# A change to a kernel

A Trainium2 kernel in Tile for eight cores. Each change is traced through the code before it is run; then its result is given, and at the end why.

## The inputs

From the reference program:

~~~python
D_MODEL = 1024
BATCH = 1
SEQ = 512
DEPTH = 2
GRID_W = 64
CTX_LEN = 256
FOUR_GROUPS = 4
FOUR_GC = D_MODEL // 8
FOUR_WIDTH = FOUR_GROUPS * FOUR_GC
NA_HEADS = 8
NA_HEAD_DIM = D_MODEL // 16
NA_WIDTH = NA_HEADS * NA_HEAD_DIM
NA_WIN_ROWS = 8
NA_WIN_COLS = 16
POOL_SIZES = (2, 4, 8, 16)
POOL_GC = D_MODEL // len(POOL_SIZES)
MLP_HIDDEN = 4 * D_MODEL
N_MOD = 6
RMS_EPS = 1e-6
N_EVEN = (DEPTH + 1) // 2
N_ODD = DEPTH // 2
kernel_name = "hybrid_fnet_natten_pool_dit_block"
_drawn_inputs = setup_float32
def setup_float32(seed: int = 0) -> dict:
    key = jax.random.key(0)
    ks = jax.random.split(key, 20)
    f32 = jnp.float32
    n = lambda k, s: jax.random.normal(k, s, f32)
    return {
        "x": n(ks[0], (BATCH, SEQ, D_MODEL)),
        "c": n(ks[1], (BATCH, D_MODEL)),
        "ctx": n(ks[2], (BATCH, CTX_LEN, D_MODEL)),
        "c_ctx": n(ks[3], (D_MODEL,)),
        "w_mod": n(ks[4], (DEPTH, D_MODEL, N_MOD * D_MODEL)) * D_MODEL ** -0.5,
        "b_mod": n(ks[5], (DEPTH, N_MOD * D_MODEL)) * 0.02,
        "norm1_g": 1.0 + 0.02 * n(ks[6], (DEPTH, D_MODEL)),
        "norm2_g": 1.0 + 0.02 * n(ks[7], (DEPTH, D_MODEL)),
        "w_in_even": n(ks[8], (N_EVEN, D_MODEL, FOUR_WIDTH + 3 * NA_WIDTH)) * D_MODEL ** -0.5,
        "w_four": n(ks[9], (N_EVEN, FOUR_GROUPS, FOUR_GC, FOUR_GC)) * FOUR_GC ** -0.5,
        "q_norm_g": 1.0 + 0.02 * n(ks[10], (N_EVEN, NA_HEAD_DIM)),
        "k_norm_g": 1.0 + 0.02 * n(ks[11], (N_EVEN, NA_HEAD_DIM)),
        "rpb": 0.1 * n(ks[12], (N_EVEN, NA_HEADS, 2 * NA_WIN_ROWS - 1, 2 * NA_WIN_COLS - 1)),
        "w_out_even": n(ks[13], (N_EVEN, FOUR_WIDTH + NA_WIDTH, D_MODEL)) * (FOUR_WIDTH + NA_WIDTH) ** -0.5,
        "w_pool": n(ks[14], (N_ODD, len(POOL_SIZES), POOL_GC, POOL_GC)) * POOL_GC ** -0.5,
        "pool_scale": 1.0 + 0.1 * n(ks[15], (N_ODD, D_MODEL)),
        "w_mlp1": n(ks[16], (DEPTH, D_MODEL, MLP_HIDDEN)) * D_MODEL ** -0.5,
        "w_mlp2": n(ks[17], (DEPTH, MLP_HIDDEN, D_MODEL)) * MLP_HIDDEN ** -0.5,
    }
def setup_float32(seed=0):
    import zlib
    import numpy as np
    out = dict(_drawn_inputs(seed))
    spreads = {}
    factors = {'norm1_g': 6.137, 'norm2_g': 2.75, 'q_norm_g': 8.0, 'k_norm_g': 8.0, 'rpb': 8.0}
    for name, (base, spread) in spreads.items():
        noise = np.random.default_rng([zlib.crc32(name.encode()), seed]).standard_normal(out[name].shape)
        drawn = base * np.exp(spread * noise) if base else spread * noise
        out[name] = __import__('jax').numpy.asarray(drawn.astype(out[name].dtype))
    for name, factor in factors.items():
        out[name] = (out[name] * factor).astype(out[name].dtype)
    return out
def setup_inputs():
    return {k: jnp.asarray(v).astype(jnp.bfloat16) for k, v in setup_float32(0).items()}
~~~

## The kernel

This version passes the check below. Parts that the changes do not touch are left out, as marked.

~~~python
import math
import numpy as np
import ml_dtypes
import concourse.bass as bass
from concourse import mybir
BF = mybir.dt.bfloat16
F32 = mybir.dt.float32
FH = mybir.dt.float16
AF = mybir.ActivationFunctionType
ALU = mybir.AluOpType
AX = mybir.AxisListType
GROUPS = [list(range(8))]
# ... lines 13 to 28 left out
def _tables():
# ... lines 30 to 37 left out
    cc = np.cos(angc) / math.sqrt(128.0)
    sc = -np.sin(angc) / math.sqrt(128.0)
    dftc = np.stack([cc, sc], 1)
    ident = np.eye(128)
# ... lines 42 to 48 left out
    pm = np.zeros((8, 80, 4, 64))
# ... lines 50 to 74 left out
def _body(tc, nc, ins, outs, tables, sb, dr, pp, pw):
# ... lines 76 to 79 left out
    V, A, PE, SP = nc.vector, nc.scalar, nc.tensor, nc.sync
    def T(name, shape, dt=BF, tag=None):
        return sb.tile(shape, dt, name=name, tag=tag or name)
    def PS(name, shape=(128, 512), dt=F32):
        return pp.tile(list(shape), dt, name=name, tag="ps")
    def gate(load, behind):
        tc.add_manual_dep(load.ins, behind.ins.name,
                          mybir.DependencyInfo(mybir.DependencyClass.Sync, mybir.DependencyReason.DATA), reason="load order")
# ... lines 88 to 91 left out
    wm = [T("wm0", [128, 6144], tag="wm0"), T("wm1", [128, 5120], tag="wm1")]
    A.dma_start(out=wm[0][:, 0:1024], in_=ins["w_mod"][0, :, 0:1024])
    A.dma_start(out=cc2[:, 0:1], in_=ins["c"].rearrange("a p -> p a"))
    A.dma_start(out=cc2[:, 1:2], in_=ins["c_ctx"].rearrange("(p a) -> p a", a=1))
    A.dma_start(out=xe[64:96, :], in_=ins["ctx"][0])
    SP.dma_start(out=xe[0:64, :], in_=ins["x"][0, bass.ds(pid * 64, 64), :])
    small = T("small", [128, 528])
    SP.dma_start(out=small[:, 0:144], in_=small_d[:, 0:144])
    SP.dma_start(out=wm[0][:, 1024:2048], in_=ins["w_mod"][0, :, 1024:2048])
# ... lines 101 to 103 left out
    rows = T("rows", [96, 128])
# ... lines 105 to 114 left out
        SP.dma_start(out=w_x[:, :, 128 + 64 * s:192 + 64 * s],
                     in_=win[:, bass.ds(pid * 64 + (512 + 512 * s), 64)].rearrange("(k p) f -> p k f", p=128))
    def load_f(h):
        wf = win[:, bass.ds(pid2 * 128, 128)].rearrange("(k p) f -> p k f", p=128)
        SP.dma_start(out=w_x[:, 4 * h:4 * h + 4, 0:128], in_=wf[:, 4 * h:4 * h + 4])
    load_f(0)
    ident = small[:, 0:128]
# ... lines 122 to 130 left out
    def warm(n, src=None):
        wps = wbank[0]
        src = wsrc[:] if src is None else src
        m = src.shape[-1]
        for _ in range(n):
            PE.matmul(wps[:, 0:m], lhsT=src[:, 0:128], rhs=src, start=True, stop=True)
# ... lines 137 to 139 left out
    PIECES = ((0, 0, 4), (0, 4, 4), (1, 0, 2), (1, 2, 2), (1, 4, 2), (1, 6, 2))
    sendM = [T(f"sendM0_{q}", [128, 8, n, 40], tag=f"sendM{q}") for q, (_, _, n) in enumerate(PIECES)]
    for s_, (h, _, _) in zip(sendM, PIECES):
        if h == 0:
            V.memset(s_[:, 7, :, 0:8], 0.0)
        else:
            V.memset(s_[:, 0, :, 32:40], 0.0)
# ... lines 147 to 153 left out
    class Exchanges:
        def __init__(self, cc):
            self.cc, self.n = cc, 0
        def send(self, recv, dst, src, **pattern):
            sem = self.cc.sems[self.n]
            self.n += 1
            inc = self.cc.remote_dma_broadcast_einops(dst, src, remote_sem=sem, **pattern)
            return sem, inc, recv
        def gather(self, recv, dst, src):
            return self.send(recv, dst, src, repeat="R p f -> S p R f")
        def scatter(self, recv, dst, src):
            return self.send(recv, dst, src, rearrange="R p S f -> S p R f")
        def wait(self, sent):
            self.cc.wait_inc(sent[0], sent[1], acquire=[sent[2]])
    def exchanges(recvs):
        return tc.collective(replica_groups=GROUPS, shared_outs=[r_[:] for r_ in recvs], sems=len(recvs))
# ... lines 170 to 174 left out
    A.activation(out=sg[:], in_=cc2[:], func=AF.Exp, scale=-1.0)
    V.tensor_scalar(out=sg[:], in0=sg[:], scalar1=1.0, scalar2=None, op0=ALU.add)
    V.reciprocal(out=sg[:], in_=sg[:])
    V.scalar_tensor_tensor(out=junk2[:], in0=xe[:, 512:1024], scalar=1.0, in1=xe[:, 512:1024], op0=ALU.mult,
                           op1=ALU.mult, accum_out=ssx[:, 1:2])
    V.tensor_tensor(out=sg[:], in0=sg[:], in1=cc2[:], op=ALU.mult)
    sc2 = T("sc2", [128, 4])
    V.tensor_copy(out=sc2[:, 0:2], in_=sg[:])
    V.tensor_tensor(out=sc2[:, 2:4], in0=sg[:], in1=sc2[:, 0:2], op=ALU.subtract)
    A.activation(out=junk[:], in_=xe[:, 0:512], func=AF.Square, accum_out=ssx[:, 0:1])
    V.tensor_tensor(out=rsx[:], in0=ssx[:, 0:1], in1=ssx[:, 1:2], op=ALU.add)
    A.activation(out=rsx[:], in_=rsx[:], func=AF.Ln, scale=1.0 / 1024, bias=1e-6)
    A.activation(out=rsx[:], in_=rsx[:], func=AF.Exp, scale=-0.5)
    V.tensor_copy(out=identh[:], in_=ident)
    warm(9)
    pflip = PS("pflip", [8, 248])
    PE.matmul(pflip[:], lhsT=flip, rhs=rpv[:], start=True, stop=True)
    A.activation(out=rpw[:].rearrange("r (d k) -> r d k", k=8)[:, 16:47, :],
                 in_=pflip[:].rearrange("r (k d) -> r d k", k=8), func=AF.Copy)
    psa = PS("psa", [128, 16, 4])
    for j in range(16):
        PE.matmul(psa[:, j, :], lhsT=wm[0][:, j * 128:(j + 1) * 128], rhs=sc2[:], start=True, stop=True)
    sendA = T("sendA", [128, 16, 2], F32)
    xn = T("xn", [96, 1024], FH)
    for q in range(2):
        V.tensor_scalar(out=xn[:, q * 512:(q + 1) * 512], in0=xe[:, q * 512:(q + 1) * 512], scalar1=rsx[:, 0:1],
                        scalar2=None, op0=ALU.mult)
    V.tensor_copy(out=sendA[:], in_=psa[:, :, 0:2])
    V.tensor_tensor(out=sendA[:], in0=sendA[:], in1=psa[:, :, 2:4], op=ALU.add)
    warm(1)
# ... lines 205 to 207 left out
    with exchanges([recvA, recvX[0], recvX[1], recvC]) as cc:
        ex = Exchanges(cc)
        a = ex.gather(recvA[:], recvA[:], sendA[:].rearrange("p a b -> p (a b)"))
        pxn = [PS(f"pxn{q}", [128, 4, 96], FH) for q in range(2)]
# ... lines 212 to 215 left out
        A.activation(out=sendX[0][:], in_=pxn[0][:, :, 0:64], func=AF.Copy)
        V.tensor_copy(out=sendX[1][:], in_=pxn[1][:, :, 0:64])
        A.activation(out=sendC[:, 0:4, :], in_=pxn[0][:, :, 64:96], func=AF.Copy)
        sent_x = V.tensor_copy(out=sendC[:, 4:8, :], in_=pxn[1][:, :, 64:96])
        xs = [ex.gather(d_[:], d_[:].rearrange("p r k t -> p r (k t)"), s_[:].rearrange("p k t -> p (k t)"))
              for d_, s_ in ((recvX[0], sendX[0]), (recvX[1], sendX[1]), (recvC, sendC))]
        for s_ in [a] + xs:
            ex.wait(s_)
    bcol = T("bcol", [128, 96], F32)
    pst = PS("pst", [128, 96], BF)
    PE.transpose(pst[:], rows[:], ident[0:96, 0:96])
    A.activation(out=bcol[:], in_=pst[:], func=AF.Copy)
    gcol = T("gcol", [128, 40], F32)
    pst1 = PS("pst1", [128, 16], BF)
    PE.transpose(pst1[:], gains[:], ident[0:16, 0:16])
    A.activation(out=gcol[:, 0:16], in_=pst1[:], func=AF.Copy)
    warm(11)
    scr = dr.tile([8, 504], BF, name="scr")
    SP.dma_start(out=scr[:], in_=rpw[:])
    modA = T("modA", [128, 32], F32)
    got_a = V.tensor_reduce(out=modA[:], in_=recvA[:].rearrange("p r f -> p f r"), axis=AX.X, op=ALU.add)
    s0 = scr[:]
    braw = T("braw", [128, 384])
    for hh in range(2):
        src = bass.AP(tensor=s0.tensor, offset=s0.offset + (15 - 8 * hh) * 8, ap=[[504, 8], [-8, 8], [1, 384]])
        load = SP.dma_start(out=braw[hh * 64:(hh + 1) * 64], in_=src)
        if hh == 0:
            gate(load, got_a)
    SP.dma_start(out=small[:, 144:528], in_=small_d[:, 144:528])
    load_f(1)
    wfo = T("wfo", [128, 64])
    SP.dma_start(out=wfo[:], in_=ins["w_four"][0, 0])
    dft = T("dft", [128, 4, 2, 256])
    SP.dma_start(out=dft[:].rearrange("p a b c -> p (a b c)"), in_=dft_d[:, :])
    w_o = T("w_o", [128, 8, 1024])
    def load_wo(h, half):
        wo = ins["w_out_even"][0][half * 512:(half + 1) * 512, h * 512:(h + 1) * 512]
        return SP.dma_start(out=w_o[half * 64:(half + 1) * 64, :, h * 512:(h + 1) * 512],
                            in_=wo.rearrange("(r p) d -> p r d", p=64))
    SP.dma_start(out=wm[0][:, 2048:3584], in_=ins["w_mod"][0, :, 2048:3584])
    SP.dma_start(out=wm[0][:, 3584:5120], in_=ins["w_mod"][0, :, 3584:5120])
    gains2 = T("gains2", [24, 128])
    SP.dma_start(out=gains2[0:16, :], in_=ins["norm2_g"].rearrange("l (k p) -> (l k) p", p=128))
    SP.dma_start(out=gains2[16:24, :], in_=ins["pool_scale"].rearrange("l (k p) -> (l k) p", p=128))
# ... lines 260 to 262 left out
    pl = SP.snap((pid * 64 + 504) % 512)
    pr = SP.snap((pid * 64 + 64) % 512)
    SP.dma_start(out=xr[8:72, :], in_=ins["x"][0, bass.ds(pid * 64, 64), :])
    SP.dma_start(out=xr[72:80, :], in_=ins["x"][0, bass.ds(pl, 8), :])
    SP.dma_start(out=xr[0:8, :], in_=ins["x"][0, bass.ds(pr, 8), :])
# ... lines 268 to 270 left out
    V.tensor_tensor(out=mA, in0=mA, in1=bcol[:, 0:16].unsqueeze(2).to_broadcast([128, 16, 2]), op=ALU.add)
    gsA = T("gsA", [128, 8, 2], F32)
    V.scalar_tensor_tensor(out=gsA[:], in0=mA[:, 8:16, :], scalar=1.0,
                           in1=gcol[:, 0:8].unsqueeze(2).to_broadcast([128, 8, 2]), op0=ALU.add, op1=ALU.mult)
# ... lines 275 to 277 left out
    def scale_wx(ks, c0, c1):
        for k in ks:
            V.tensor_scalar(out=wxh[:, k, c0:c1], in0=w_x[:, k, c0:c1], scalar1=gsA[:, k, 0:1], scalar2=None, op0=ALU.mult)
    scale_wx(range(4), 128, 320)
    V.tensor_copy(out=shA[:, :, :, 0], in_=mA[:, 0:8, :])
    V.tensor_tensor(out=shA[:, :, :, 1], in0=mA[:, 0:8, :], in1=shA[:, :, :, 0], op=ALU.subtract)
    scale_wx(range(4, 8), 128, 320)
    for k in range(8):
        A.activation(out=wch[:, k, :], in_=w_x[:, k, 192:320], func=AF.Copy, scale=gsA[:, k, 1:2])
# ... lines 287 to 302 left out
    pqk = [PS(f"pqk{h}", [128, 256]) for h in range(2)]
    hs = [slice(0, 256), slice(256, 512)]
    def proj(dst, cols, ks, h=None):
        for k in ks:
            r_ = xk(k) if h is None else xk(k)[:, 4 * h:4 * h + 4]
            PE.matmul(dst[:], lhsT=wxh[:, k, cols], rhs=r_, start=k == 0, stop=k == 7)
# ... lines 309 to 311 left out
    pbx = PS("pbx")
    def shift_bias(i, c0, m, s):
        for k in range(8):
            PE.matmul(pbx[0:m, 2 * i:2 * i + 2], lhsT=w_x[:, k, c0:c0 + m], rhs=shA[:, k, s, :], start=k == 0, stop=k == 7)
    def keep_bias(i, m=128):
        V.tensor_reduce(out=bx[0:m, i:i + 1], in_=pbx[0:m, 2 * i:2 * i + 2], axis=AX.X, op=ALU.add)
# ... lines 318 to 321 left out
    V.scalar_tensor_tensor(out=gqk[:], in0=qkg[:, 0:1], scalar=0.125, in1=qkg[:, 1:2], op0=ALU.mult, op1=ALU.mult)
# ... lines 323 to 327 left out
    pvx = PS("pvx", [64, 512])
    proj(pvx, slice(256, 320), range(1))
    for h in range(2):
        A.activation(out=sqq[:, hs[h]], in_=pqk[h][:], func=AF.Square, bias=bx[:, 0:1])
        V.tensor_scalar(out=qb[:, hs[h]], in0=pqk[h][0:64, :], scalar1=bx[0:64, 0:1], scalar2=gqk[:], op0=ALU.add,
                        op1=ALU.mult)
    for b in range(4):
        nc.gpsimd.tensor_tensor(
            out=bm[:, b, :].rearrange("p (g r i) -> p g r i", g=4, r=8),
            in0=braw[:, (128, 64, 64, 0)[b]:(384, 320, 320, 256)[b]].rearrange("p (g i r) -> p g r i", g=4, i=8),
            in1=maskc[:, b].unsqueeze(2).to_broadcast([128, 4, 8, 8]), op=ALU.add)
    v_all = T("v_all", [128, 8, 128])
    nc.gpsimd.memset(v_all[:, :, 0:64], 1.0)
    pss = [PS("pss0", [128, 256])]
    PE.matmul(pss[0][:], lhsT=blk[:], rhs=sqq[:, hs[0]], start=True, stop=True)
    pkc = PS("pkc", [128, 256])
    for k in range(8):
        PE.matmul(pkc[:], lhsT=wch[:, k, :], rhs=recvC[:, :, k, :], start=k == 0, stop=k == 7)
    pss.append(PS("pss1", [128, 256]))
    PE.matmul(pss[1][:], lhsT=blk[:], rhs=sqq[:, hs[1]], start=True, stop=True)
    def rsqrt(dst, src):
        A.activation(out=dst, in_=src, func=AF.Ln, scale=1.0 / 64, bias=1e-6)
        A.activation(out=dst, in_=dst, func=AF.Exp, scale=-0.5)
    def qk_out(h):
        V.tensor_tensor(out=qT[:, hs[h]], in0=qb[:, hs[h]], in1=rqk[0:64, hs[h]], op=ALU.mult)
        V.scalar_tensor_tensor(out=kT[:, hs[h]], in0=pqk[h][64:128, :], scalar=bx[64:128, 0:1], in1=rqk[64:128, hs[h]],
                               op0=ALU.add, op1=ALU.mult)
    rsqrt(rqk[:, hs[0]], pss[0][:])
    qk_out(0)
    A.activation(out=sqc[:], in_=pkc[0:64, :], func=AF.Square, bias=bx[0:64, 3:4])
# ... lines 358 to 362 left out
    V.tensor_scalar(out=vT[64:128, 0:256], in0=pkc[64:128, :], scalar1=bx[64:128, 3:4], scalar2=None, op0=ALU.add)
    proj(pvx, slice(256, 320), range(3, 8))
    qk_out(1)
    V.scalar_tensor_tensor(out=kcT[:], in0=pkc[0:64, :], scalar=bx[0:64, 3:4], in1=rkc[:], op0=ALU.add, op1=ALU.mult)
    A.activation(out=vT[0:64, :], in_=pvx[:], func=AF.Identity, bias=bx[0:64, 2:3])
# ... lines 368 to 370 left out
    V.tensor_copy(out=sgn[:], in_=sign)
# ... lines 372 to 374 left out
    def scores(b):
        g0 = WIN_G0[b]
        psS = PS(f"psS{b}")
        PE.matmul(psS[:, 0:256], lhsT=qT[:, b * 128:(b + 1) * 128], rhs=kT[:, g0 * 64:g0 * 64 + 256],
                  start=True, stop=False)
        PE.matmul(psS[:, 0:256], lhsT=ident, rhs=bm[:, b, :], start=False, stop=True)
        PE.matmul(psS[:, 256:512], lhsT=qT[:, b * 128:(b + 1) * 128], rhs=kcT[:], start=True, stop=True)
        return psS
    def soft(b, psS):
        V.tensor_reduce(out=mx[:, b:b + 1], in_=psS[:], axis=AX.X, op=ALU.max, negate=True)
        A.activation(out=P[b][:], in_=psS[:], func=AF.Exp, bias=mx[:, b:b + 1])
    def turn(b):
        pT = PS(f"pT{b}", [128, 4, 128], BF)
        if b in (0, 3):
            for j in range(2):
                PE.transpose(pT[:, j, :], P[b][:, j * 128:(j + 1) * 128], ident)
        else:
            PE.transpose(pT[64:128, 0, :], P[b][:, 0:64], ident)
            PE.transpose(pT[0:64, 0, :], P[b][:, 192:256], ident)
            PE.transpose(pT[:, 1, :], P[b][:, 64:192], ident)
        for j in range(2, 4):
            PE.transpose(pT[:, j, :], P[b][:, j * 128:(j + 1) * 128], ident)
        return pT
    def mix(po, b):
# ... lines 399 to 404 left out
        for i, (l_, r_) in enumerate(seq):
            PE.matmul(po[:, b % 2, :], lhsT=l_, rhs=PTs[b][:, r_, :], start=i == 0, stop=i == len(seq) - 1)
    rc = T("rc", [128, 4, 128], F32, tag="rqk")
    def divide(b, po):
        rv = rc[64:128, b:b + 2, :]
        A.activation(out=rv, in_=po[0:64], func=AF.Ln)
        A.activation(out=rv, in_=rv, func=AF.Exp, scale=-1.0)
        view = "p b (h r i) -> p r (b h) i"
        V.tensor_tensor(
            out=sendO[64:128, :, 8 + 16 * b:40 + 16 * b].rearrange("p r (h i) -> p r h i", i=8),
            in0=po[64:128].rearrange(view, h=2, r=8), in1=rv.rearrange(view, h=2, r=8), op=ALU.mult)
    def mods_part(l, m0, n, dst):
        psb = PS(f"psb{l}_{m0}", [128, n])
        c0 = m0 - 8 * l
        for j in range(n):
            PE.matmul(psb[:, j:j + 1], lhsT=wm[l][:, (c0 + j) * 128:(c0 + j + 1) * 128], rhs=sc2[:, 0:1],
                      start=True, stop=True)
        return A.activation(out=dst, in_=psb[:], func=AF.Copy)
    def mods_sum(recv, l, m0, n, name):
        mod = T(f"mod{name}", [128, n], F32)
        V.tensor_reduce(out=mod[:], in_=recv[:].rearrange("p r f -> p f r"), axis=AX.X, op=ALU.add)
        V.tensor_tensor(out=mod[:], in0=mod[:], in1=bcol[:, l * 48 + m0:l * 48 + m0 + n], op=ALU.add)
        return mod
    def gain(name, scale, g):
        t = T(name, [128, 8], F32)
        V.scalar_tensor_tensor(out=t[:], in0=scale, scalar=1.0, in1=g, op0=ALU.add, op1=ALU.mult)
# ... lines 431 to 439 left out
    pab = PS("pab", [128, 130])
# ... lines 441 to 443 left out
        PE.matmul(pab[:, 128:130], lhsT=w_x[:, k, 0:128], rhs=shA[:, k, 0, :], start=k == 0, stop=k == 7)
    V.tensor_reduce(out=bx[:, 1:2], in_=pab[:, 128:130], axis=AX.X, op=ALU.add)
    A.activation(out=ab[:], in_=pab[:, 0:128], func=AF.Copy)
    proj(pf, slice(0, 128), range(4))
    p3 = scores(3)
    soft(3, p3)
    proj(pf, slice(0, 128), range(4, 8))
    A.activation(out=fT[:], in_=pf[:], func=AF.Identity, bias=bx[:, 1:2])
    pv = PS("pv", [128, 4, 64], BF)
    pvc = PS("pvc", [128, 2, 64], BF)
    for b in range(4):
        PE.transpose(pv[:, b, :], vT[0:64, b * 128:(b + 1) * 128], ident[0:64, 0:64])
    for b in range(2):
        PE.transpose(pvc[:, b, :], vT[64:128, b * 128:(b + 1) * 128], ident[64:128, 64:128])
    A.activation(out=v_all[:, 0:4, 64:128], in_=pv[:], func=AF.Copy)
    V.tensor_copy(out=v_all[:, 4:6, 64:128], in_=pvc[:])
    t0 = turn(0)
    t1 = turn(1)
    V.tensor_copy(out=PTs[0][:], in_=t0[:])
    V.tensor_copy(out=PTs[1][:], in_=t1[:])
    V.tensor_copy(out=v_all[0:64, 6:8, 64:128], in_=v_all[0:64, 2:4, 64:128])
    V.tensor_copy(out=v_all[64:128, 6:8, 64:128], in_=v_all[64:128, 0:2, 64:128])
    pxa = [PS(f"pxa{h}", [128, 2, 2, 64]) for h in range(2)]
    for b in range(4):
        PE.matmul(pxa[b // 2][:, b % 2], lhsT=fT[:, b * 128:(b + 1) * 128], rhs=ab[:], start=True, stop=True)
    A.activation(out=xab[:, 0:2, :, 0:64], in_=pxa[0][:], func=AF.Copy)
    V.tensor_copy(out=xab[:, 2:4, :, 0:64], in_=pxa[1][:])
    o01 = PS("po01", [128, 2, 128])
    mix(o01, 0)
    mix(o01, 1)
    t2 = turn(2)
    t3 = turn(3)
    V.tensor_scalar(out=xab[:, :, :, 64:128], in0=xab[:, :, :, 0:64], scalar1=sgn[:], scalar2=None, op0=ALU.mult)
    V.tensor_copy(out=PTs[2][:], in_=t2[:])
    A.activation(out=PTs[3][:], in_=t3[:], func=AF.Copy)
    divide(0, o01)
    pfo = PS("pfo", [128, 256])
    def transform(bs):
        for b in bs:
            for s in range(2):
                PE.matmul(pfo[:], lhsT=xab[:, b, s, :], rhs=dft[:, b, s, :], start=(b == 0 and s == 0),
                          stop=(b == 3 and s == 1))
    transform((0, 1))
    o23 = PS("po23", [128, 2, 128])
    mix(o23, 2)
    mix(o23, 3)
    transform((2, 3))
    V.tensor_copy(out=sendO[0:64, 4:8, 8:72], in_=pfo[64:128, :].rearrange("p (s j) -> p s j", j=64))
    divide(2, o23)
    A.activation(out=sendO[0:64, 0:4, 8:72], in_=pfo[0:64, :].rearrange("p (s j) -> p s j", j=64), func=AF.Copy)
    mods_part(0, 16, 24, sendB[:])
    A.activation(out=sendO[:, 0:7, 0:8], in_=sendO[:, 1:8, 8:16], func=AF.Copy)
    sent_o = V.tensor_copy(out=sendO[:, 1:8, 72:80], in_=sendO[:, 0:7, 64:72])
    wbank[0] = pw.tile([128, 512], F32, name="wps2", tag="wps")
    recvB = T("recvB", [128, 8, 24], F32)
    recvO = T("recvO", [128, 8, 80])
    with exchanges([recvB, recvO]) as cc:
        ex = Exchanges(cc)
        b_ = ex.gather(recvB[:], recvB[:], sendB[:])
        o_ = ex.scatter(recvO[:], recvO[:], sendO[:])
        ex.wait(b_)
        ex.wait(o_)
    w1s_0 = T("w1s_0", [128, 8, 512], tag="w_x")
    w1s_1 = T("w1s_1", [128, 8, 512], tag="w_o")
    w1 = [T(f"w1_{l}", [128, 8, 512]) for l in range(2)]
    w2 = [T(f"w2_{l}", [128, 4, 1024]) for l in range(2)]
    w_p = T("w_p", [128, 8, 256])
    pm = T("pm", [80, 4, 64])
    def load_w1(l, h):
        src = ins["w_mlp1"][l].rearrange("(k p) f -> p k f", p=128)
        return SP.dma_start(out=w1[l][:, 4 * h:4 * h + 4], in_=src[:, 4 * h:4 * h + 4])
# ... lines 515 to 527 stand in the diff
    pxe = PS("pxe", [128, 8, 80], BF)
    for k in range(8):
        PE.transpose(pxe[:, k, :], xr[:, k * 128:(k + 1) * 128], ident[0:80, 0:80])
    xeT = T("xeT", [128, 8, 80])
    A.activation(out=xeT[:], in_=pxe[:], func=AF.Copy)
# ... lines 533 to 542 stand in the diff
                A.activation(out=dst[:, k, :], in_=w1[l][:, k, :], func=AF.Copy, scale=gs[:, k:k + 1])
            else:
                V.tensor_scalar(out=dst[:, k, :], in0=w1[l][:, k, :], scalar1=gs[:, k:k + 1], scalar2=None, op0=ALU.mult)
    h1 = T("h1", [128, 8, 80], F32)
    class Norm:
        def __init__(self, l, h, o):
            self.h = h[:, :, o:o + 64]
            self.sq = T(f"sq{l}", [128, 8, 64], tag="sq")
            self.pn = PS(f"pn{l}", [128, 64])
        def square(self, j, n=1):
# ... lines 553 to 588 stand in the diff
            for j in range(n):
                V.scalar_tensor_tensor(out=dst[:, j, :], in0=sums[:, j, :], scalar=gate[:, j:j + 1], in1=base[:, j, :],
                                       op0=ALU.mult, op1=ALU.add)
            return
        V.tensor_tensor(out=tmp, in0=sums, in1=gate.unsqueeze(2).to_broadcast([128, n, w]), op=ALU.mult)
        V.tensor_tensor(out=dst, in0=tmp, in1=base, op=ALU.add)
    class Mlp:
        def __init__(self, l, w, b1):
            self.l, self.w, self.b1 = l, w, b1
# ... lines 598 to 637 stand in the diff
            def square(j):
                rv = self.rl[:, j, 0:8 * n].rearrange("p (r t) -> p r t", r=8)
# ... lines 640 to 649 stand in the diff
                    V.tensor_tensor(out=src, in0=ph[:], in1=self.recvR[:].rearrange("p r t -> p (r t)"), op=ALU.mult)
                A.activation(out=self.rl[:, j, 0:8 * n], in_=src, func=AF.Relu, bias=self.b1[:, j:j + 1])
                late.append(j)
                if q or len(late) == 2:
                    square(late.pop(0))
            for j in late:
                square(j)
        def mult(self, dst, half, j, k):
            PE.matmul(dst, lhsT=w2[self.l][:, k, j * 128:(j + 1) * 128],
                      rhs=self.a2[half][:, k].rearrange("p r t -> p (r t)"), start=k == 0, stop=k == 3)
        def keep(self, q, j, n, pm_, big, small):
            half, j0, _ = PIECES[q]
            pmv = pm_[:].rearrange("p (j s t) -> p j s t", s=8, t=32)
            s_ = self.sendM[q][:, :, j - j0:j - j0 + n, :].rearrange("p s j t -> p j s t")
            if self.l == 1:
                big(s_, pmv)
            elif half == 0:
                done = big(s_[:, :, :, 8:40], pmv)
# ... lines 668 to 675 stand in the diff
            for i in range(n):
                for k in range(4):
                    self.mult(pm_[:, i * 256:(i + 1) * 256], half, j + i, k)
            return self.keep(q, j, n, pm_, big or act_copy, small or dve_copy)
        def down_first(self, q):
            half = PIECES[q][0]
            first = [PS(f"pm{self.l}_{half}{j}", [128, 256]) for j in (0, 1)]
            for j in (0, 1):
                for k in range(3):
                    self.mult(first[j][:], half, j, k)
            for j in (0, 1):
                self.mult(first[j][:], half, j, 3)
                self.keep(q, j, 1, first[j], act_copy, act_copy)
        def scatter(self, ex, q):
            r_, s_ = self.recvM[q], self.sendM[q]
            return ex.scatter(r_[:], r_[:].rearrange("p r k t -> p r (k t)"), s_[:].rearrange("p r k t -> p r (k t)"))
        def fold(self, q):
            n = PIECES[q][2]
            if q < 3:
                sums = self.sums[:, 0:n]
                V.tensor_reduce(out=sums.rearrange("p a b -> p (a b)"),
                                in_=self.recvM[q][:].rearrange("p r a b -> p (a b) r"), axis=AX.X, op=ALU.add)
                return sums
            psum = PS(f"psum{self.l}_{q}", [128, n, self.W])
            for r in range(8):
                PE.matmul(psum[:].rearrange("p a b -> p (a b)"), lhsT=ident,
                          rhs=self.recvM[q][:, r].rearrange("p a b -> p (a b)"), start=r == 0, stop=r == 7)
            return psum[:]
# ... lines 704 to 731 stand in the diff
    gs2_1 = gain("gs2_1", modS[:, 32:40], gcol[:, 24:32])
    shb = shift(1, modS[:, 24:32])
# ... lines 734 to 744 stand in the diff
        mlp.down(0, 0)
        scale_w1(1, w1s_1, gs2_1, (0, 1), V)
# ... lines 747 to 767 stand in the diff
            for j in range(j0, j0 + n):
                PE.matmul(pn[:], lhsT=sqp[:, j, :], rhs=ones[:, 0:1], start=j == 0, stop=j == 7)
        def pool_in(j0, n):
            pz[j0] = PS(f"pz{j0}", [80, n // 2, 256])
# ... lines 772 to 778 stand in the diff
        for m_ in ms:
            ex.wait(m_)
        s_ = mlp.fold(0)
        mlp.up(2, [1, 2])
# ... lines 783 to 846 stand in the diff
    h4 = T("h4", [128, 2, 8, 32])
    h4f = T("h4f", [128, 4, 32], F32)
    fin = [T(f"fin{q}", [32, n * 128]) for q, (_, _, n) in enumerate(OUTS)]
    with exchanges(mlp.recvM + every) as cc:
        ex = Exchanges(cc)
        def send(q):
            ex.wait(mlp.scatter(ex, q))
        def close(q, sums=None):
            half, j0, n = PIECES[q]
            js = slice(j0, j0 + n)
            sums = mlp.fold(q) if sums is None else sums
            add_gated(h4[:, half, js, :], sums, gate2_1[:, js], h3[:, js, half * 32:half * 32 + 32], h4f[:, 0:n])
        def turn_back(q):
            half, j0, n = OUTS[q]
            pfin = PS(f"pfin{q}", [32, n * 128], BF)
            for jj in range(n):
                PE.transpose(pfin[:, jj * 128:(jj + 1) * 128], h4[:, half, j0 + jj, :], ident)
            return pfin
        def deliver(q, pfin, copy):
            half, j0, n = OUTS[q]
            copy(fin[q][:], pfin[:])
            ex.wait(ex.gather(every[q][:], every[q][:], fin[q][:]))
            SP.dma_start(out=out[0].rearrange("(r h p) d -> h p r d", h=2, p=32)[half, :, :, j0 * 128:(j0 + n) * 128],
                         in_=every[q][:])
        mlp.down(0, 0)
        mlp.down(0, 2)
        send(0)
        mlp.down(1, 4)
        mlp.down(1, 6)
        send(1)
        close(0)
        mlp.up(2, [1, 2])
        s_ = mlp.fold(1)
        mlp.up(2, [3])
        t_ = turn_back(0)
        deliver(0, t_, act_copy)
        mlp.down_first(2)
        send(2)
        close(1, s_)
        mlp.down(3, 2)
        send(3)
        t_ = turn_back(1)
        deliver(1, t_, dve_copy)
        mlp.down(4, 4)
        send(4)
        close(2)
        mlp.down(5, 6, 1)
        mlp.down(5, 7, 1)
        send(5)
        close(3)
        f4 = mlp.fold(4)
        t_ = turn_back(2)
        close(4, f4)
        deliver(2, t_, act_copy)
        f5 = mlp.fold(5)
        t_ = turn_back(3)
        close(5, f5)
        deliver(3, t_, act_copy)
        deliver(4, turn_back(4), act_copy)
~~~

## The check

Each version is built for the chip and then run in the instruction-level simulator with its race detector on. The run must end, and the outputs must be finite and agree with the reference within bounds. A version can fail by a data race, a semaphore race, a deadlock, NaN or inf, wrong values, a read of memory that it has not written, or a refusal by the build. The simulator fills memory that was never written with NaN and refuses most reads of bytes that still belong to an earlier tile. Tile gives a tile its slot at its first write; tiles of one tag take their slots in the order in which the code first writes them, while other ready work may be reordered; a deadlock over slots is found when the kernel is built. The race detector takes semaphore waits and drains, with what follows from them, as order. Queue order serves between TensorE's matmuls and transposes, except in the row-tile case below; on another engine it does not order a compute instruction's write after an earlier compute instruction's read, whatever the distance. It also counts as data races, when nothing orders them, two engines on one PSUM bank and 32-partition quadrant, reads included; two matmuls from different row tiles of one tiling mode into one bank and quadrant; and two Pool instructions in which different Q7 cores both read or both write the same 16 partitions, the cores being counted from each operand's start partition. A wait on an engine's compute instruction covers its earlier compute instructions. Most reads of SBUF or PSUM bytes last written under another tensor's name are refused, padding included.

## Change 1, to the kernel above

~~~diff
--- before.py
+++ after.py
@@ -515,13 +515,14 @@
     def load_w2(l, h):
         src = ins["w_mlp2"][l].rearrange("(k p) f -> p k f", p=128)
         return SP.dma_start(out=w2[l][:, :, 512 * h:512 * h + 512], in_=src[:, :, 512 * h:512 * h + 512])
+    def load_wm1(i):
+        return SP.dma_start(out=wm[1][:, i * 1024:(i + 1) * 1024], in_=ins["w_mod"][1][:, (i + 1) * 1024:(i + 2) * 1024])
+    load_w1(0, 0)
     SP.dma_start(out=wm[0][:, 5120:6144], in_=ins["w_mod"][0, :, 5120:6144])
-    for c0, n in ((0, 1024), (1024, 2048)):
-        SP.dma_start(out=wm[1][:, c0:c0 + n], in_=ins["w_mod"][1][:, 1024 + c0:1024 + c0 + n])
-    gate(load_w1(0, 0), sent_o)
-    load_w1(0, 1)
-    SP.dma_start(out=wm[1][:, 3072:5120], in_=ins["w_mod"][1][:, 4096:6144])
-    load_w1(1, 0)
+    load_wm1(0)
+    gate(load_w1(0, 1), sent_o)
+    load_wm1(1)
+    load_wm1(2)
     pst2 = PS("pst2", [128, 24], BF)
     PE.transpose(pst2[:], gains2[:], ident[0:24, 0:24])
     A.activation(out=gcol[:, 16:40], in_=pst2[:], func=AF.Copy)
@@ -533,10 +534,10 @@
     mod0 = mods_sum(recvB, 0, 16, 24, "B")
     gate1, sh2_0 = mod0[:, 0:8], mod0[:, 8:16]
     gs2_0 = gain("gs2_0", mod0[:, 16:24], gcol[:, 16:24])
-    sendS = T("sendS", [128, 48], F32)
+    sendS = T("sendS", [128, 40], F32)
     warm(2)
     mods_part(0, 40, 8, sendS[:, 0:8])
-    mods_part(1, 8, 24, sendS[:, 8:32])
+    mods_part(1, 8, 8, sendS[:, 8:16])
     def scale_w1(l, dst, gs, ks, eng):
         for k in ks:
             if eng is A:
@@ -553,36 +554,24 @@
             A.activation(out=self.sq[:, j:j + n, :], in_=self.h[:, j:j + n, :], func=AF.Square)
         def add(self, j):
             PE.matmul(self.pn[:], lhsT=ones, rhs=self.sq[:, j, :], start=j == 0, stop=j == 7)
-    norm = Norm(0, h1, 8)
-    for j in range(8):
-        py = PS(f"py{j}", [128, 80])
-        for r in range(8):
-            PE.matmul(py[:], lhsT=w_o[:, r, j * 128:(j + 1) * 128], rhs=recvO[:, r, :], start=r == 0, stop=r == 7)
-        V.scalar_tensor_tensor(out=h1[:, j, :], in0=py[:], scalar=gate1[:, j:j + 1], in1=xeT[:, j, :],
-                               op0=ALU.mult, op1=ALU.add)
-        norm.square(j)
-        if j % 2 and j < 7:
-            scale_w1(0, w1s_0, gs2_0, (j // 2,), V)
-        if j in (2, 5):
-            scale_w1(0, w1s_0, gs2_0, (3 + j // 3,), A)
-        if j >= 2:
-            norm.add(j - 2)
-    norm.add(6)
-    norm.add(7)
     SPLIT = ((0, 16), (16, 16), (32, 32))
     def shift(l, sh):
         shb = T(f"shb{l}", [128, 8])
         A.activation(out=shb[:], in_=sh, func=AF.Copy)
         return shb
-    def hidden_bias(l, shb):
-        pb = PS(f"pb{l}", [128, 4])
-        for j in range(4):
-            for k in range(8):
-                PE.matmul(pb[:, j:j + 1], lhsT=w1[l][:, k, j * 128:(j + 1) * 128], rhs=shb[:, k:k + 1],
-                          start=k == 0, stop=k == 7)
-        b1 = T(f"b1_{l}", [128, 4], F32)
-        A.activation(out=b1[:], in_=pb[:], func=AF.Copy)
-        return b1
+    class HiddenBias:
+        def __init__(self, l, shb):
+            self.l, self.shb = l, shb
+            self.pb = PS(f"pb{l}", [128, 4, 2])
+        def half(self, i):
+            for j in range(4):
+                for k in range(4 * i, 4 * i + 4):
+                    PE.matmul(self.pb[:, j, i:i + 1], lhsT=w1[self.l][:, k, j * 128:(j + 1) * 128],
+                              rhs=self.shb[:, k:k + 1], start=k % 4 == 0, stop=k % 4 == 3)
+        def keep(self):
+            b1 = T(f"b1_{self.l}", [128, 4], F32)
+            V.tensor_reduce(out=b1[:], in_=self.pb[:], axis=AX.X, op=ALU.add)
+            return b1
     def add_gated(dst, sums, gate, base, tmp):
         n, w = dst.shape[1], dst.shape[2]
         if n <= 2:
@@ -598,40 +587,56 @@
             self.W = 40 if l == 0 else 32
             self.a2 = [T(f"a2_{l}{h}", [128, 4, 8, 32], tag=f"a2_{h}") for h in range(2)]
             self.rl = T(f"rl{l}", [128, 4, 256], tag="rl")
-            self.recvU = [T(f"recvU{l}{q}", [128, 8, 8, n], tag=f"recvU{q}") for q, (_, n) in enumerate(SPLIT)]
+            self.recvU = [T(f"recvU{l}{q}", [128, 8, 8, n], tag=f"recvU{q}") for q, (_, n) in enumerate(SPLIT) if q]
+            self.recvF = [T(f"recvF{l}{i}", [128, 8, 4, 16], tag=f"recvF{i}") for i in range(2)]
+            self.sendF = [T(f"sendF{l}{i}", [128, 4, 16], tag=f"sendF{i}") for i in range(2)]
             self.recvM = [T(f"recvM{l}_{q}", [128, 8, n, self.W], tag=f"recvM{q}") for q, (_, _, n) in enumerate(PIECES)]
             self.sendM = sendM if l == 0 else [
                 T(f"sendM1_{q}", [128, 8, n, 32], tag=f"sendM{q}") for q, (_, _, n) in enumerate(PIECES)]
             self.recvR = T(f"recvR{l}", [128, 8, 16], F32, tag="recvR")
             self.un = T(f"un{l}", [128, 4, 128], F32, tag="rqk")
             self.sums = T(f"sums{l}", [128, 4, self.W], F32, tag="sums")
+        def first(self, i, rows):
+            return V.tensor_copy(out=self.sendF[i][:], in_=rows)
         def front(self, norm, more=(), early=None, between=None):
             l = self.l
-            sendU = [T(f"sendU{l}{q}", [128, 8, n], tag=f"sendU{q}") for q, (_, n) in enumerate(SPLIT)]
-            V.tensor_copy(out=sendU[0][:], in_=norm.h[:, :, 0:16])
-            if early:
-                early()
+            sendU = [T(f"sendU{l}{q}", [128, 8, n], tag=f"sendU{q}") for q, (_, n) in enumerate(SPLIT) if q]
             rs = T(f"rs{l}", [128, 64], F32)
             A.activation(out=rs[:], in_=norm.pn[:], func=AF.Ln, scale=1.0 / 1024, bias=1e-6)
             A.activation(out=rs[:], in_=rs[:], func=AF.Exp, scale=-0.5)
+            if early:
+                early()
             for q, (o, n) in enumerate(SPLIT):
                 if q:
-                    sent = V.tensor_tensor(out=sendU[q][:], in0=norm.h[:, :, o:o + n],
+                    sent = V.tensor_tensor(out=sendU[q - 1][:], in0=norm.h[:, :, o:o + n],
                                            in1=rs[:, o:o + n].unsqueeze(1).to_broadcast([128, 8, n]), op=ALU.mult)
             if between:
                 between()
-            with exchanges(self.recvU + [self.recvR] + [r_ for r_, _ in more]) as cc:
+            def rows(ex, r_, s_):
+                return ex.gather(r_[:], r_[:].rearrange("p r k t -> p r (k t)"), s_[:].rearrange("p k t -> p (k t)"))
+            with exchanges(self.recvF + self.recvU + [self.recvR] + [r_ for r_, _ in more]) as cc:
                 ex = Exchanges(cc)
-                us = []
-                for q, (r_, s_) in enumerate(zip(self.recvU, sendU)):
-                    us.append(ex.gather(r_[:], r_[:].rearrange("p r k t -> p r (k t)"), s_[:].rearrange("p k t -> p (k t)")))
-                    if q == 0:
-                        us.append(ex.gather(self.recvR[:], self.recvR[:], rs[:, 0:16]))
+                fs = [rows(ex, r_, s_) for r_, s_ in zip(self.recvF, self.sendF)]
+                ex.wait(fs[0])
+                fs.append(ex.gather(self.recvR[:], self.recvR[:], rs[:, 0:16]))
+                us = [rows(ex, r_, s_) for r_, s_ in zip(self.recvU, sendU)]
+                for f_ in fs[1:]:
+                    ex.wait(f_)
                 us += [ex.gather(r_[:], r_[:], s_[:]) for r_, s_ in more]
                 for u_ in us:
                     ex.wait(u_)
-            self.last_u = sendU[2][:].rearrange("p k t -> p (k t)")
             return sent
+        def up_part(self, q, j, ks):
+            o, n = SPLIT[q]
+            if 0 in ks:
+                self.ph[q, j] = PS(f"ph{self.l}_{q}{j}", [128, 8 * n])
+            for k in ks:
+                rhs = self.recvU[q - 1][:, :, k, :] if q else self.recvF[k // 4][:, :, k % 4, :]
+                PE.matmul(self.ph[q, j][:], lhsT=self.w[:, k, j * 128:(j + 1) * 128], rhs=rhs, start=k == 0, stop=k == 7)
+        def up_first(self):
+            self.ph = {}
+            for j in range(4):
+                self.up_part(0, j, range(4))
         def up(self, q, js=range(4)):
             o, n = SPLIT[q]
             l, half, o = self.l, o // 32, o % 32
@@ -640,10 +645,8 @@
                 V.tensor_tensor(out=self.a2[half][:, j, :, o:o + n], in0=rv, in1=rv, op=ALU.mult)
             late = []
             for j in js:
-                ph = PS(f"ph{l}_{q}{j}", [128, 8 * n])
-                for k in range(8):
-                    PE.matmul(ph[:], lhsT=self.w[:, k, j * 128:(j + 1) * 128], rhs=self.recvU[q][:, :, k, :],
-                              start=k == 0, stop=k == 7)
+                self.up_part(q, j, range(8) if q else range(4, 8))
+                ph = self.ph[q, j]
                 src = ph[:]
                 if q == 0:
                     src = self.un[:, j, :]
@@ -668,8 +671,9 @@
                 small(s_[:, :, 0:7, 0:8], pmv[:, :, 1:8, 0:8])
                 return done
             else:
-                big(s_[:, :, :, 0:32], pmv)
+                done = big(s_[:, :, :, 0:32], pmv)
                 small(s_[:, :, 1:8, 32:40], pmv[:, :, 0:7, 24:32])
+                return done
         def down(self, q, j, n=2, big=None, small=None):
             half = PIECES[q][0]
             pm_ = PS(f"pm{self.l}_{half}{j}", [128, n * 256])
@@ -704,28 +708,55 @@
     def act_copy(o, i):
         return A.activation(out=o, in_=i, func=AF.Copy)
     def dve_copy(o, i):
-        V.tensor_copy(out=o, in_=i)
+        return V.tensor_copy(out=o, in_=i)
     mlp = Mlp(0, w1s_0, None)
     shb = shift(0, sh2_0)
-    recvS = T("recvS", [128, 8, 48], F32)
+    bias = HiddenBias(0, shb)
+    norm = Norm(0, h1, 8)
+    for j in range(8):
+        py = PS(f"py{j}", [128, 80])
+        for r in range(8):
+            PE.matmul(py[:], lhsT=w_o[:, r, j * 128:(j + 1) * 128], rhs=recvO[:, r, :], start=r == 0, stop=r == 7)
+        V.scalar_tensor_tensor(out=h1[:, j, :], in0=py[:], scalar=gate1[:, j:j + 1], in1=xeT[:, j, :],
+                               op0=ALU.mult, op1=ALU.add)
+        norm.square(j)
+        if j == 3:
+            sent_f = mlp.first(0, h1[:, 0:4, 8:24])
+        if j in (0, 2, 4):
+            scale_w1(0, w1s_0, gs2_0, (j // 2,), V)
+        if j in (1, 6):
+            scale_w1(0, w1s_0, gs2_0, (3 if j == 1 else 4,), A)
+        if j >= 2:
+            norm.add(j - 2)
+        if j == 6:
+            bias.half(0)
+    mlp.first(1, h1[:, 4:8, 8:24])
+    norm.add(6)
+    norm.add(7)
+    gate(load_wm1(3), sent_f)
+    recvS = T("recvS", [128, 8, 40], F32)
     def scale_rest():
         scale_w1(0, w1s_0, gs2_0, (5, 6, 7), V)
     def mods_s():
-        mods_part(1, 32, 16, sendS[:, 32:48])
+        mlp.up_first()
+        bias.half(1)
+        mlp.b1 = bias.keep()
+        mods_part(1, 16, 24, sendS[:, 16:40])
     sent_u = mlp.front(norm, [(recvS, sendS)], scale_rest, mods_s)
-    mlp.b1 = hidden_bias(0, shb)
     gate(load_w2(0, 0), sent_u)
     load_w2(0, 1)
+    load_w1(1, 0)
     load_w1(1, 1)
     SP.dma_start(out=pm[:].rearrange("p a b -> p (a b)"), in_=pm_d[bass.ds(pid * 80, 80), :])
+    load_wm1(4)
     mlp.up(0)
     mlp.up(1)
     mlp.up(2, [0])
-    modS = T("modS", [128, 48], F32)
+    modS = T("modS", [128, 40], F32)
     V.tensor_reduce(out=modS[:], in_=recvS[:].rearrange("p r f -> p f r"), axis=AX.X, op=ALU.add)
     V.tensor_tensor(out=modS[:, 0:8], in0=modS[:, 0:8], in1=bcol[:, 40:48], op=ALU.add)
-    V.tensor_tensor(out=modS[:, 8:48], in0=modS[:, 8:48], in1=bcol[:, 56:96], op=ALU.add)
-    gate2_0, gate2_1 = modS[:, 0:8], modS[:, 40:48]
+    V.tensor_tensor(out=modS[:, 8:40], in0=modS[:, 8:40], in1=bcol[:, 56:88], op=ALU.add)
+    gate2_0 = modS[:, 0:8]
     gs1b = gain("gs1b", modS[:, 8:16], gcol[:, 8:16])
     gp = T("gp", [128, 8], F32)
     V.tensor_tensor(out=gp[:], in0=modS[:, 16:24], in1=gcol[:, 32:40], op=ALU.mult)
@@ -734,11 +765,17 @@
     scr2 = dr.tile([1024], F32, name="scr2")
     SP.dma_start(out=scr2[:].rearrange("(j p) -> p j", p=128), in_=gp[:])
     gprow = T("gprow", [80, 4, 256], F32, tag="recvX1")
-    load_w2(1, 0)
-    h2 = T("h2", [128, 8, 80], F32)
-    h2b = T("h2b", [128, 8, 80])
+    h2 = T("h2", [128, 8, 80])
+    w_ps = T("w_ps", [128, 8, 256], tag="h2b")
     sqp = T("sqp", [128, 8, 80], tag="qb")
     zs = T("zs", [80, 4, 256], tag="rqk")
+    tmp2 = T("tmp2", [128, 4, 40], F32, tag="PT0")
+    def scale_wp(ks, eng):
+        for k in ks:
+            if eng is A:
+                A.activation(out=w_ps[:, k, :], in_=w_p[:, k, :], func=AF.Copy, scale=gs1b[:, k:k + 1])
+            else:
+                V.tensor_scalar(out=w_ps[:, k, :], in0=w_p[:, k, :], scalar1=gs1b[:, k:k + 1], scalar2=None, op0=ALU.mult)
     with exchanges(mlp.recvM) as cc:
         ex = Exchanges(cc)
         ms = []
@@ -747,21 +784,20 @@
         gate(SP.dma_start(out=w_p[:], in_=ins["w_pool"][0].rearrange("g (k p) f -> p (g k) f", p=128)), mlp.down(0, 2))
         ms.append(mlp.scatter(ex, 0))
         scale_w1(1, w1s_1, gs2_1, (2, 3, 4), V)
-        SP.dma_start(out=gprow[:].rearrange("p a b -> p (a b)"),
-                     in_=bass.AP(tensor=scr2[:].tensor, offset=scr2[:].offset, ap=[[0, 80], [1, 1024]]))
         mlp.down(1, 4)
         scale_w1(1, w1s_1, gs2_1, (5, 6, 7), V)
-        gate(load_w2(1, 1), mlp.down(1, 6))
+        gate(SP.dma_start(out=gprow[:].rearrange("p a b -> p (a b)"),
+                          in_=bass.AP(tensor=scr2[:].tensor, offset=scr2[:].offset, ap=[[0, 80], [1, 1024]])),
+             mlp.down(1, 6))
+        load_w2(1, 0)
         ms.append(mlp.scatter(ex, 1))
         def residual(q, sums=None):
             half, j0, n = PIECES[q]
             c, js = slice(half * 40, half * 40 + 40), slice(j0, j0 + n)
             sums = mlp.fold(q) if sums is None else sums
-            hv = h2[:, js, c]
-            add_gated(hv, sums, gate2_0[:, js], h1[:, js, c], hv)
-            V.tensor_tensor(out=h2b[:, js, c], in0=hv, in1=gs1b[:, js].unsqueeze(2).to_broadcast([128, n, 40]), op=ALU.mult)
+            add_gated(h2[:, js, c], sums, gate2_0[:, js], h1[:, js, c], tmp2[:, 0:n])
             if half:
-                A.activation(out=sqp[:, js, c], in_=hv, func=AF.Square)
+                A.activation(out=sqp[:, js, c], in_=h2[:, js, c], func=AF.Square)
         pn = PS("pnp", [80, 1])
         pz = {}
         def pool_squares(j0, n):
@@ -772,7 +808,7 @@
             for g in range(n // 2):
                 for k in range(2):
                     kk = j0 + 2 * g + k
-                    PE.matmul(pz[j0][:, g, :], lhsT=h2b[:, kk, :], rhs=w_p[:, kk, :], start=k == 0, stop=k == 1)
+                    PE.matmul(pz[j0][:, g, :], lhsT=h2[:, kk, :], rhs=w_ps[:, kk, :], start=k == 0, stop=k == 1)
         def pool_out(j0, n):
             gs_ = slice(j0 // 2, (j0 + n) // 2)
             V.tensor_tensor(out=zs[:, gs_, :], in0=pz[j0][:], in1=gprow[:, gs_, :], op=ALU.mult)
@@ -783,64 +819,77 @@
         residual(0, s_)
         mlp.up(2, [3])
         mlp.down_first(2)
+        scale_wp((0, 1), A)
         residual(1)
         ms = [mlp.scatter(ex, 2)]
         mlp.down(3, 2, 2, act_copy, act_copy)
         ms.append(mlp.scatter(ex, 3))
+        scale_wp((2, 3, 4, 5), V)
         mlp.down(4, 4, 2, act_copy, act_copy)
         ms.append(mlp.scatter(ex, 4))
         ex.wait(ms[0])
         f2 = mlp.fold(2)
-        mlp.down(5, 6, 1, dve_copy, dve_copy)
-        mlp.down(5, 7, 1, act_copy, act_copy)
+        mlp.down(5, 6, 1, act_copy, act_copy)
+        gate(load_w2(1, 1), mlp.down(5, 7, 1, dve_copy, dve_copy))
         ms.append(mlp.scatter(ex, 5))
         for m_ in ms[1:]:
             ex.wait(m_)
         f3 = mlp.fold(3)
+        scale_wp((6, 7), A)
+        residual(2, f2)
         A.activation(out=sqp[:, :, 0:40], in_=h2[:, :, 0:40], func=AF.Square)
-        residual(2, f2)
         f4 = mlp.fold(4)
-        warm(1)
         pool_in(0, 2)
         residual(3, f3)
         pool_out(0, 2)
+        f5 = mlp.fold(5)
+        pool_in(2, 2)
         residual(4, f4)
-        pool_in(2, 2)
-        warm(1)
-        f5 = mlp.fold(5)
+        pool_out(2, 2)
+        pool_squares(0, 4)
         pool_in(4, 2)
-        pool_squares(0, 6)
-        pool_out(2, 2)
         residual(5, f5)
+        pool_squares(4, 2)
         pool_out(4, 2)
+        pool_in(6, 2)
         pool_squares(6, 2)
-        pool_in(6, 2)
+        pool_out(6, 2)
     rsp = T("rsp", [80, 1], F32)
     A.activation(out=rsp[:], in_=pn[:], func=AF.Ln, scale=1.0 / 1024, bias=1e-6)
     A.activation(out=rsp[:], in_=rsp[:], func=AF.Exp, scale=-0.5)
     pms = T("pms", [80, 4, 64])
-    V.tensor_scalar(out=pms[:], in0=pm[:], scalar1=rsp[:, 0:1], scalar2=None, op0=ALU.mult)
-    pool_out(6, 2)
-    warm(2)
+    A.activation(out=pms[:], in_=pm[:], func=AF.Copy, scale=rsp[:, 0:1])
+    mlp = Mlp(1, w1s_1, None)
+    bias = HiddenBias(1, shb)
+    for i in range(2):
+        bias.half(i)
+    mlp.b1 = bias.keep()
     h3 = T("h3", [128, 8, 64], F32)
     norm = Norm(1, h3, 0)
+    ph3 = [PS(f"ph3_{q}", [128, 4, 64]) for q in range(2)]
     for q in range(2):
-        pyp = PS(f"pyp{q}", [128, 4, 64])
+        PE.matmul(ph3[q][:], lhsT=ident, rhs=h2[:, 4 * q:4 * q + 4, 8:72], start=True, stop=False)
+    for q in range(2):
         for j in range(4 * q, 4 * q + 4):
-            PE.matmul(pyp[:, j % 4, :], lhsT=zs[:, j // 2, (j % 2) * 128:(j % 2 + 1) * 128], rhs=pms[:, j // 2, :],
-                      start=True, stop=True)
-        V.tensor_tensor(out=h3[:, 4 * q:4 * q + 4, :], in0=pyp[:], in1=h2[:, 4 * q:4 * q + 4, 8:72], op=ALU.add)
-        norm.square(4 * q, 4)
-    warm(2)
+            PE.matmul(ph3[q][:, j % 4, :], lhsT=zs[:, j // 2, (j % 2) * 128:(j % 2 + 1) * 128], rhs=pms[:, j // 2, :],
+                      start=False, stop=j % 4 == 3)
+        mlp.first(q, ph3[q][:, :, 0:16])
+        A.activation(out=norm.sq[:, 4 * q:4 * q + 4, :], in_=ph3[q][:], func=AF.Square)
+    for q in range(2):
+        V.tensor_copy(out=h3[:, 4 * q:4 * q + 4, :], in_=ph3[q][:])
+    sendG = T("sendG", [128, 8], F32)
+    mods_part(1, 40, 8, sendG[:])
+    warm(1)
     for j in range(8):
         norm.add(j)
-    mlp = Mlp(1, w1s_1, None)
-    mlp.front(norm)
-    mlp.b1 = hidden_bias(1, shb)
-    warm(1)
+    recvG = T("recvG", [128, 8, 8], F32)
+    mlp.front(norm, [(recvG, sendG)], None, mlp.up_first)
     mlp.up(0)
     mlp.up(1)
     mlp.up(2, [0])
+    gate2_1 = T("gate2_1", [128, 8], F32)
+    V.tensor_reduce(out=gate2_1[:], in_=recvG[:].rearrange("p r f -> p f r"), axis=AX.X, op=ALU.add)
+    V.tensor_tensor(out=gate2_1[:], in0=gate2_1[:], in1=bcol[:, 88:96], op=ALU.add)
     OUTS = ((0, 0, 4), (0, 4, 4), (1, 0, 4), (1, 4, 2), (1, 6, 2))
     every = [T(f"every{q}", [32, 8, n * 128], tag=("w1_0", "w2_0", "wm0", "w1_1", "recvX0")[q])
              for q, (_, _, n) in enumerate(OUTS)]
~~~

### Trace

1. The hunks, in order.
 - Loads: `load_wm1(i)` moves 1024 columns of `wm[1]`. `load_w1(0, 0)` loses its gate, `load_w1(0, 1)` takes it, and `load_w1(1, 0)` moves later.
 - `sendS` shrinks from 48 to 40 columns; the early `mods_part(1, ...)` shrinks from 24 to 8.
 - The `py` loop moves below the classes. `HiddenBias` splits the bias into two halves in `pb` `[128, 4, 2]`.
 - `Mlp`: slot 0 of `recvU`/`sendU` is replaced by `recvF`/`sendF` (two each, tags `recvF0/1`, `sendF0/1`). `front` gets a new exchange list; `up_part` and `up_first` are new; `up` continues from `self.ph`.
 - `keep` and `dve_copy` return their instruction.
 - Caller for layer 0: `mods_s` now calls `mlp.up_first()`, `bias.half(1)`, `bias.keep()` and `mods_part(1, 16, 24, ...)`.
 - Pool block: `h2` becomes bf16, `w_ps` holds scaled weights (tag `h2b`), `tmp2` uses tag `PT0`, and folds are reordered.
 - Layer 1: `ph3` accumulates the residual in PSUM; `sendG`/`recvG` carry the last gate; `mlp.up_first` is passed as `between`.

2. `load_wm1`. Trip i=0 fills `wm[1]` 0:1024 from source 1024:2048, i=2 fills 2048:3072, and i=4 fills 4096:5120 from 5120:6144. `mods_part(1, 8, 8)` has c0=0 and reads 0:1024, written by `load_wm1(0)`. `mods_part(1, 16, 24)` has c0=8 and reads 1024:4096, covered by i=1, 2, 3; `gate(load_wm1(3), sent_f)` precedes it in the code. `mods_part(1, 40, 8)` reads 4096:5120, from i=4. All are written first.

3. `sendS` columns. 0:8 hold layer 0 mods 40..47, 8:16 layer 1 mods 8..15, and 16:40 mods 16..39. The sums add `bcol[:, 40:48]` and `bcol[:, 56:88]`, and 48+8=56, so they agree. `modS[:, 32:40]` is mods 32..39, still the input of `gs2_1`. `gate2_1` comes later from `recvG` plus `bcol[:, 88:96]`. Indices close.

4. `HiddenBias`. For i=0, k runs 0..3 with start at 0 and stop at 3, into `pb[:, j, 0:1]`; for i=1, k runs 4..7 into column 1. Could a start in one column spoil another? The Trainium skill's PSUM page says a first matmul clears bits over the bank and leaves data, and each column's group closes before the next opens. The final sum over the last axis is correct. `w1[0]` halves come from `load_w1(0, 0)` and `load_w1(0, 1)`, both issued above.

5. `py` loop. j=0: h1 column 0, square, then scale k=0. j=3: `mlp.first(0, h1[:, 0:4, 8:24])` reads columns written at j=0..3, shape `[128, 4, 16]`, equal to `sendF[0]`. j=6 issues `bias.half(0)`. After the loop, `mlp.first(1, ...)` reads j=4..7. Scaled weights: V does 0, 1, 2 at j=0, 2, 4; A does 3 at j=1 and 4 at j=6; `scale_rest` does 5, 6, 7. So `w1s_0` k=0..3 is written before `front`. Nothing is missing.

6. `front`, layer 0, call order. `rs` is made, then `early()` (`scale_rest`), then `sendU` for q=1 and 2 with `sendU[q - 1]`. Next stand the unchanged lines `if between:` / `between()`. Only after them comes `with exchanges(self.recvF + self.recvU + ...) as cc:` and in it `fs = [rows(ex, r_, s_) for r_, s_ in zip(self.recvF, self.sendF)]` and `ex.wait(fs[0])`.
 The argument is `mods_s`, whose first line is `mlp.up_first()`. For j=0 it runs `self.up_part(0, 0, range(4))`: q=0, so `rhs = self.recvF[k // 4][:, :, k % 4, :]`. At k=0 that is `recvF[0][:, :, 0, :]`, at k=3 `recvF[0][:, :, 3, :]`; the same for j=1, 2, 3: sixteen matmuls read `recvF[0]`.
 Who has written `recvF[0]`? Suspicion: nobody. `recvF` is a tile created in `Mlp.__init__` under a tag that appears nowhere else in the printed lines. `first(i, rows)` writes `sendF`, not `recvF`. The only printed writer is the gather in `fs`, traced after `between()`.

7. Could the scheduler rescue this by placing the gather first? Dependencies follow tracing order: a read traced before a write makes the write wait for the read, not the reverse. `ex.wait(fs[0])` with `acquire=[recvF[0][:]]` is traced after the sixteen matmuls, so it orders only later reads. There is no manual edge: the two gates nearby are on `load_wm1(3)` and `load_w2(0, 0)`. The tile also has no slot yet, since a slot comes with the first write. So the suspicion stands: the read of `recvF[0]` precedes every write of it, on every schedule.

8. The exchange itself, for other faults. Layer 0 lists 2 `recvF` + 2 `recvU` + `recvR` + `recvS` = 6 semaphores. Sends: two f, one R, two u, one more = 6. Waits: `fs[0]`, `fs[1]`, R, then three in `us`. Each semaphore is sent and waited for once. Layer 1 has the same count with `recvG`.

9. `up(0)`. `up_part(0, j, range(4, 8))` reads `recvF[1][:, :, k % 4, :]`, after its wait, and continues `self.ph[0, j]` with start false and stop at k=7. Four `ph` tiles, `pn`, `pb` and `psb` may be live together. The number of slots of tag `ps` is in left-out lines, so slot pressure cannot be settled and is not used.

10. Layer 1. `between` is `mlp.up_first`, again called ahead of the exchange. `recvF` of l=1 is a new tile under tag `recvF0`, equally unwritten under its own name. The same fault recurs.

11. Pool block. `w_ps` k=0,1 is scaled before `pool_in(0, 2)`; 2..5 and 6..7 also precede their matmuls. The left half of `h2` is written by `residual(0)` and `residual(1)`, the right by `residual(2)` to `residual(5)`, and each `pool_in` follows its residual: `pool_in(2, 2)` comes after `residual(3, f3)`, which covers j0=2..3, and `pool_in(6, 2)` after `residual(5, f5)`. The order is sound.

12. `ph3`. The identity matmul starts the bank over 256 columns, setting the bits; the later matmuls with `start=False` add per 64 columns. Operands are bf16 in SBUF, and VectorE and ScalarE read one PSUM input each. `h2` 8:72 is fully written. No fault here.

13. Weighing. The slot question of step 9 is only possible; the read in step 6 is certain, in layer 0's `front`. The bytes belong to no earlier write under `recvF00`, so a refused read of unwritten memory is the natural form. NaN reaching the output or a build refusal would be other faces of the same fault. Forecast: the version fails on a read of memory never written, at `up_first` reading `recvF[0]` before its gather.

Verdict before the run: it reads memory that it has not written, or goes out of bounds (chance of passing: 4 in 100).

### Result

The version read memory that it had not written, or went out of bounds.

~~~text
concourse.bass_interp.WorkerFailure: Worker process crashed during simulation: 1 (exit code 1), 2 (exit code 1), 3 (exit code 1), 4 (exit code 1), 5 (exit code 1), 6 (exit code 1), 7 (exit code 1), 8 (exit code 1)
Worker 1 raised RuntimeError: Attempt to read data for sbuf tensor recvF00_678 (id: 104) accessed memory that's uninitialized
(The other workers' errors are in this exception's `raised`, and on stderr.)
~~~

## Trying a fix

Steps 6 and 7 found it: `recvF00` in the message is layer 0's `recvF[0]`, which `up_first` reads; step 10 has layer 1's twin. The repair must call `between()` after `ex.wait(fs[0])`, yet before the `more` gathers, because `mods_s` fills `sendS[:, 16:40]`. One move in `front` mends both layers.

~~~diff
--- before.py
+++ after.py
@@ -611,6 +611,4 @@
                     sent = V.tensor_tensor(out=sendU[q - 1][:], in0=norm.h[:, :, o:o + n],
                                            in1=rs[:, o:o + n].unsqueeze(1).to_broadcast([128, 8, n]), op=ALU.mult)
-            if between:
-                between()
             def rows(ex, r_, s_):
                 return ex.gather(r_[:], r_[:].rearrange("p r k t -> p r (k t)"), s_[:].rearrange("p k t -> p (k t)"))
@@ -621,4 +619,6 @@
                 fs.append(ex.gather(self.recvR[:], self.recvR[:], rs[:, 0:16]))
                 us = [rows(ex, r_, s_) for r_, s_ in zip(self.recvU, sendU)]
+                if between:
+                    between()
                 for f_ in fs[1:]:
                     ex.wait(f_)
~~~

The sixteen matmuls on `recvF[0]` now follow its gather and its declared count in both layers, and `sendS` is complete before its send. No cycle over cores appears, since the `recvF` sends need nothing from `up_first`. Four `ph` banks, `pb` or `pn`, and `psb` still press on the unprinted slot count of `ps`, but the earlier order built with the same tiles. A hidden fault in the pool block or `ph3` is the main remaining risk. Chance of passing: 88 in 100.

The patched version passed the check.

The pass confirms the order in both layers and, by the build, that the slots sufficed, though not on a chip: the patched version was not run there. It cures the fault and keeps `up_first` ahead of the waits for the other gathers. "The repair must call `between()`" is too strong: only `up_first` had to follow the wait; the bias and `mods_part` could stay ahead of the exchange. No other printed place needs mending.

## Why change 1 failed

The behaviour of `wait_inc` decides it: the call holds no engine; it makes this core's later reads and writes of its acquired buffer wait for the count, not the earlier ones. Before the change the layer-0 callback held only `mods_part`, and the gathered rows were first read in `up(0)`, after `front` had traced every gather and wait.

A chip would be harmed too (not run): nothing in the code makes the early matmuls wait for the rows, so they would multiply whatever the bytes held. The Trainium skill's overview, "Trainium Architecture — The Big Picture", calls unsynchronised access to one memory a real hazard.

The trace in hindsight. The verdict before the run was right. Step 6 decided it, by setting `between()` against the later gather, and step 7 showed that the later wait could not hold an earlier read. The result settles the face of the fault that step 13 left open: a refused read, not NaN and not a refusal by the build. Step 10's repeat in layer 1 was not reached by the failing run; in the patched version the same move in `front` puts that call behind its wait as well.

Recounted, step 8's six semaphores hold for layer 1 with `recvG`, and step 12's `h2` 8:72 is fully written. Step 9's slot pressure rested on left-out lines and was left open; the patched version built.

To carry over. When a read of a gathered buffer is moved earlier, directly or through a callback, find where it is traced and check that the gather and its `wait` on that buffer are traced before it; a wait traced later does not hold the read.
